# Two gated attention layers: relative-bias softmax, then stick-breaking, with layer norms

A Trainium2 kernel in raw Bass, and a series of changes to it. Each change is traced through the code, then its result is given.

SP streams 132 weight chunks, two halves for each of 66 pairs, through the two places of `raw`. For every half ACT copies the chunk into `w_hi` and DVE writes the remainder into `w_lo`, and PE's `project` sums three products per tile into `acc`. Eight iterations of `body_a` do softmax attention with a relative bias and a sink; an output projection, residual and norm follow, then eight iterations of stick-breaking attention and a last projection and norm. The first and last `body_a` are written out and the middle ones sit in a `Fori`. The engines are ordered only by counting semaphores such as `raw_loaded`, `hi_ready`, `lo_ready`, `half_used`, `tile_full` and `tile_free`, whose thresholds are computed from the pair or iteration number.

## The inputs

The reference program's inputs, by name, type and shape:

~~~text
x: float32 [1, 256, 2048]
meta_tokens: float32 [16, 2048]
rel_bias: float32 [32, 32]
w_in_a: float32 [1, 2048, 4608]
sinks_a: float32 [1, 32]
w_out_a: float32 [1, 2048, 2048]
w_in_b: float32 [1, 2048, 8192]
w_out_b: float32 [1, 2048, 2048]
ln_g: float32 [2, 2048]
ln_b: float32 [2, 2048]
~~~

## The kernel

This version passes the check below. Parts that the changes do not touch are left out, as marked.

~~~python
import numpy as np
import concourse.bass as bass
from concourse import mybir
from contextlib import ExitStack
D = 2048
META = 16
SEQ = 256
T = META + SEQ
BLK = 128
KT = D // 128
HALF = KT // 2
CW = 256
ALPHA = (2.0 * 2) ** 0.25
EPS = 1e-5
NEG = -1e30
A_HD = 64
A_SCALE = A_HD ** -0.5
B_SCALE = 128 ** -0.5
N_BUCKETS = 32
LOC = 384
TAB = LOC + T
SW = 272 + 144 + 16
P_K, P_V, P_Q0 = 0, 1, 2
A_ITERS = 8
P_OUT_A = P_Q0 + 2 * A_ITERS
P_B = P_OUT_A + D // CW
B_ITERS = 8
P_OUT_B = P_B + 4 * B_ITERS
N_PAIRS = P_OUT_B + D // CW
N_CHUNKS = 2 * N_PAIRS
RAW_SLOTS = 2
SPLIT_SLOTS = 4
AHEAD = SPLIT_SLOTS
def trunk(nc, xT, chunks, rel_bias, sinks, onehot, tab_mask, consts, ln_cols, ln_rows, table, out):
    f32, f32r = mybir.dt.float32, mybir.dt.float32r
    ALU, ACT, AX = mybir.AluOpType, mybir.ActivationFunctionType, mybir.AxisListType
    with ExitStack() as ctx:
        def sb(name, shape, dt=f32):
            return ctx.enter_context(nc.sbuf_tensor(name, shape, dt))
        def sem(name):
            return ctx.enter_context(nc.semaphore(name))
# ... lines 42 to 89 left out
        bank = [ctx.enter_context(nc.psum_tensor(f"bank{n}", [128, 512], f32)) for n in range(8)]
# ... lines 91 to 115 left out
        sp_ready, sp_hi_ready, sp_lo_ready = sem("sp_ready"), sem("sp_hi_ready"), sem("sp_lo_ready")
        tail_ready, w_ready, vtb_ready, vb_copied = (sem("tail_ready"), sem("w_ready"), sem("vtb_ready"),
                                                     sem("vb_copied"))
        pvb_done, ob_read, ogb_hi_ready, ogb_lo_ready, gateb_exp = (sem("pvb_done"), sem("ob_read"),
                                                                    sem("ogb_hi_ready"), sem("ogb_lo_ready"),
                                                                    sem("gateb_exp"))
        gate_den, gateb_den, rs_guess = sem("gate_den"), sem("gateb_den"), sem("rs_guess")
        ht_ready, r_ready, rows_loaded = sem("ht_ready"), sem("r_ready"), sem("rows_loaded")
        summed, fin_step, out_ready, stored = sem("summed"), sem("fin_step"), sem("out_ready"), sem("stored")
        block = ctx.enter_context(nc.Block())
        X_GROUP_A, X_GROUP_B = 4, 2
        X_A, X_B = KT // X_GROUP_A, KT // X_GROUP_B
        @block.sync
        def _(sp):
            def load(n, slot):
                sp.dma_start(raw[:, slot, :, :].rearrange("p t c -> p (t c)"), chunks[n]) \
                  .then_inc(raw_loaded[slot], 16)
            for n in range(RAW_SLOTS):
                load(n, n)
# ... lines 135 to 145 left out
        def _(pe):
            mm = nc.tensor.matmul
            def project(P, m_hi, m_lo, cols, x_from=None, between=None, token_major=False):
                for half in range(2):
                    pe.wait_ge(lo_ready, 2 * P + half + 1)
                    slot = 2 * half_slot(P) + half
                    for u in range(2):
                        if half == 0 and not (isinstance(P, int) and P == 0):
                            pe.wait_ge(tile_free[u], P)
                        for k in range(HALF):
                            kt = half * HALF + k
                            if x_from and u == 0 and kt % x_from[1] == 0:
                                pe.wait_ge(x_lo_ready, x_from[0] + kt // x_from[1] + 1)
                            whi, wlo = w_hi[:, slot, k, :], w_lo[:, slot, k, :]
                            if token_major:
                                rows = slice(u * 128, u * 128 + 128)
                                o = acc[u][:, 0:CW]
                                terms = ((m_hi[:, kt, rows], whi), (m_lo[:, kt, rows], whi),
                                         (m_hi[:, kt, rows], wlo))
                            else:
                                wc = slice(u * 128, u * 128 + 128)
                                o = acc[u][:, 0:cols.stop - cols.start]
                                terms = ((whi[:, wc], m_hi[:, kt, cols]), (whi[:, wc], m_lo[:, kt, cols]),
                                         (wlo[:, wc], m_hi[:, kt, cols]))
                            for n, (l, r) in enumerate(terms):
                                last = mm(o, l, r, start=(kt == 0 and n == 0), stop=(kt == KT - 1 and n == 2))
                        if half == 0 and u == 1:
                            last.then_inc(half_used, 1)
                        if half == 1:
                            last.then_inc(tile_full[u], 1)
                    if half == 0 and between:
                        between()
            ALL, SEQ_COLS = slice(0, T), slice(META, T)
# ... lines 179 to 209 left out
            def attend_a(i):
                def turn(c):
                    g = 4 * i + c
                    x, y, t = ptx_bank[c % 2], pty_bank[c % 2], a["t"][:, c, :]
                    pe.wait_ge(probs_ready, 3 * (g + 1))
                    if not (isinstance(i, int) and i == 0) or c >= 2:
                        pe.wait_ge(pt_copied, 2 * (g - 1))
                    nc.tensor.transpose(y[0:16, 0:128], t[:, 0:16], ident[:])
                    nc.tensor.transpose(y[0:16, 128:256], t[:, 272:288], ident[:])
                    nc.tensor.transpose(y[0:16, 256:272], t[0:16, 416:432], ident[0:16, 0:16])
                    nc.tensor.transpose(x[:, 0:128], t[:, 16:144], ident[:])
                    nc.tensor.transpose(x[:, 128:256], t[:, 288:416], ident[:])
                    nc.tensor.transpose(x[:, 256:384], t[:, 144:272], ident[:]).then_inc(pt_ready, 1)
                def value(c):
                    g = 4 * i + c
                    u, base = c // 2, 64 * (c % 2)
                    if c == 0:
                        pe.wait_ge(v_staged, 2 * (i + 1))
                    pe.wait_ge(pt_copied, 2 * (g + 1))
                    x, y = a["ptx"][:, c % 2, :], a["pty"][0:16, c % 2, :]
                    o, cols = o_a[u][base:base + 64, 0:T], slice(base, base + 64)
                    mm(o, a["VM_cur"][0:16, cols], y, start=True, stop=False)
                    mm(o[:, 0:256], a["V_cur"][:, 0, cols], x[:, 0:256], start=False, stop=False)
                    mm(o[:, 0:128], a["V_cur"][:, 1, cols], x[:, 256:384], start=False, stop=True) \
                        .then_inc(pv_done, 1)
                turn(0)
                for c in range(4):
# ... lines 237 to 239 left out
            def body_a(i, last):
                project(P_Q0 + 1 + 2 * i, x_hi, x_lo, ALL)
                if not last:
                    project(P_Q0 + 2 + 2 * i, x_hi, x_lo, ALL)
                attend_a(i)
                if not last:
                    scores_of(i + 1)
# ... lines 247 to 250 left out
            body_a(A_ITERS - 1, True)
            pe.wait_ge(og_lo_ready, KT)
            project(P_OUT_A, og_hi, og_lo, ALL)
            def shift_mean():
                pe.wait_ge(pair_sum, 1)
                mm(bank[2][:, 0:T], mean_w[:], ln["pair"], start=True, stop=True).then_inc(mean_ready, 1)
            project(P_OUT_A + 1, og_hi, og_lo, ALL, between=shift_mean)
            with pe.Fori(1, 4) as j:
                for p in range(2):
                    project(P_OUT_A + 2 * j + p, og_hi, og_lo, ALL)
            pe.wait_ge(c_summed, KT)
            pe.wait_ge(sq_summed, KT)
            mm(bank[2][:, 0:T], mean_w[:], ln["c_sum"], start=True, stop=True).then_inc(mean_ready, 1)
            mm(bank[3][:, 0:T], mean_w[:], ln["sq_sum"], start=True, stop=True).then_inc(mean_ready, 1)
            def scores_b(i):
                for u in range(2):
                    pe.wait_ge(tile_free[u], P_B + 4 * i + 2)
                    z, q, k = z_bank[u], b["q"][:, u, :], b["kT"][:, u, :]
                    if u == 0:
                        pe.wait_ge(w_ready, 3 * i)
                    mm(z[:, 0:256], k[:, 16:144], q, start=True, stop=False)
                    mm(z[:, 256:384], k[:, 144:272], q[:, 128:256], start=False, stop=False)
                    mm(z[:, 0:128], ident_r[:], causal_r[:], start=False, stop=False)
                    mm(z[:, 256:384], ident_r[:], causal_r[:], start=False, stop=True).then_inc(z_ready, 1)
                for u in range(2):
                    m = mm(zM_bank[0:16, u * SEQ:(u + 1) * SEQ], b["kT"][:, u, 0:16], b["q"][:, u, :],
                           start=(u == 0), stop=(u == 1))
                m.then_inc(z_ready, 1)
            def tails(i):
                add = dict(start=False, stop=True, skip_group_check=True)
                for u in range(2):
                    pe.wait_ge(sp_lo_ready, 2 * i + u + 1)
                    for s in (sp_hi[:, u, :], sp_lo[:, u, :]):
                        mm(z_bank[u][:, 256:384], neg_upper_r[:], s[:, 256:384], **add)
                        mm(z_bank[u][:, 0:256], neg_upper_r[:], s[:, 0:256], **add)
                        m = mm(z_bank[u][:, 128:256], neg_ones_r[:], s[:, 256:384], **add)
                    m.then_inc(tail_ready, 1)
                pe.wait_ge(sp_ready, 3 * (i + 1))
                for u in range(2):
                    zm = zM_bank[0:16, u * SEQ:(u + 1) * SEQ]
                    for s in (sp_hi[:, u, :], sp_lo[:, u, :]):
                        mm(zm, neg_ones_r[:, 0:16], s[:, 0:256], **add)
                        mm(zm[:, 128:256], neg_ones_r[:, 0:16], s[:, 256:384], **add)
                    m = mm(zm, neg_upper_m[:], b["spM"][0:16, u, :], **add)
                m.then_inc(tail_ready, 1)
            def turn_values(i):
                for u in range(2):
                    pe.wait_ge(tile_free[u], P_B + 4 * i + 3)
                    if u == 0:
                        pe.wait_ge(ob_read, 2 * i)
                    v, o = b["vT"][:, u, :], o_b[u]
                    nc.tensor.transpose(o[:, 0:128], v[:, 16:144], ident[:])
                    nc.tensor.transpose(o[:, 128:256], v[:, 144:272], ident[:])
                    nc.tensor.transpose(o[0:16, 256:384], v[:, 0:16], ident[:]).then_inc(vtb_ready, 1)
            def attend_b(i):
                pe.wait_ge(w_ready, 3 * (i + 1))
                for u in range(2):
                    pe.wait_ge(vb_copied, 4 * i + 2 * u + 2)
                    o, w = o_b[u], b["w"][:, u, :]
                    mm(o[:, 0:256], b["VM"][0:16, u, :], b["wM"][0:16, u, :], start=True, stop=False)
                    mm(o[:, 0:256], b["V"][:, u, 0:128], w[:, 0:256], start=False, stop=False)
                    mm(o[:, 128:256], b["V"][:, u, 128:256], w[:, 256:384], start=False, stop=True) \
                        .then_inc(pvb_done, 1)
            with pe.Fori(0, B_ITERS) as i:
                P = P_B + 4 * i
                project(P, x_hi, x_lo, SEQ_COLS, x_from=(X_A, X_GROUP_B))
                project(P + 1, x_hi, x_lo, ALL)
                project(P + 2, x_hi, x_lo, ALL, between=lambda: scores_b(i))
                def mid():
                    tails(i)
                    turn_values(i)
                project(P + 3, x_hi, x_lo, SEQ_COLS, between=mid)
                attend_b(i)
            pe.wait_ge(ob_read, 2 * B_ITERS)
            for n in range(8):
                j, tg = n // 4, n % 4
                if n >= 4:
                    pe.wait_ge(r_ready, n - 3)
                for q in range(4):
                    m = nc.tensor.transpose(bank[4 + n % 4][:, q * 128:(q + 1) * 128],
                                            h[:, 4 * tg + q, META + 128 * j:META + 128 * (j + 1)], ident[:])
                m.then_inc(ht_ready, 1)
            pe.wait_ge(ogb_lo_ready, KT)
            with pe.Fori(0, 4) as j:
                for p in range(2):
                    project(P_OUT_B + 2 * j + p, og_hi, og_lo, None, token_major=True)
        def wait_slot_free(eng, P, half):
            if isinstance(P, int) and P < 2:
                return
            eng.wait_ge(half_used if half == 0 else tile_full[1], P - 1)
        @block.scalar
        def _(act):
            A = nc.scalar.activation
# ... lines 344 to 347 left out
            act.dma_start(setup["consts"], consts[:, 0:4, :]).then_inc(setup_loaded, 16)
            act.dma_start(setup["sink"], sinks.to_broadcast([128, A_ITERS * 12])).then_inc(setup_loaded, 16)
            act.dma_start(neg_upper_m[:], consts[0:META, 2, 0:META]).then_inc(setup_loaded, 16)
            act.dma_start(h[:, 8:16, :], xT[:, 8:16, :]).then_inc(x_loaded, 16)
            act.dma_start(ident[:], consts[:, 0, :]).then_inc(consts_loaded, 16)
            act.dma_start(mean_w[:], consts[:, 4, :]).then_inc(consts_loaded, 16)
            act.dma_start(ln_gb[:], ln_cols).then_inc(consts_loaded, 16)
            def split_hi(P, half):
                slot = 2 * half_slot(P) + half
                act.wait_ge(raw_loaded[half], 16 * (P + 1))
                wait_slot_free(act, P, half)
                A(w_hi[:, slot, :, :], raw[:, half, :, :], ACT.Copy).then_inc(hi_ready, 1)
            def evac(P, u, dst, cols, scale=1.0):
                act.wait_ge(tile_full[u], P + 1)
                A(dst, acc[u][:, cols], ACT.Copy, scale=scale).then_inc(tile_free[u], 1)
            def x_part(n):
                act.wait_ge(x_loaded, 32)
                cut = slice(n * X_GROUP_A, (n + 1) * X_GROUP_A)
                A(x_hi[:, cut, :], h[:, cut, :], ACT.Copy).then_inc(x_hi_ready, 1)
            def guess_rstd(y, v, ready, at, done):
                act.wait_ge(ready, at)
                A(y, v, ACT.Ln).then_inc(rs_guess, 1)
                act.wait_ge(rs_guess, done + 1)
                A(y, y, ACT.Exp, scale=-0.5).then_inc(rs_guess, 1)
            x_part(0)
            split_hi(0, 0)
# ... lines 374 to 378 left out
            for n, dst in enumerate((ident_r, causal_r, neg_upper_r, neg_ones_r)):
                A(dst[:], setup["consts"][:, n, :], ACT.Copy).then_inc(consts_ready, 1)
            split_hi(1, 0)
            split_hi(1, 1)
# ... lines 383 to 388 left out
            for u in range(2):
                act.wait_ge(vt_ready, u + 1)
                A(a["V"][:, :, u * 128:(u + 1) * 128],
                  ptx_bank[u][:, 0:256].rearrange("p (a b) -> p a b", b=128), ACT.Copy).then_inc(v_copied, 1)
                A(a["VM"][0:16, u * 128:(u + 1) * 128], ptx_bank[u][0:16, 256:384], ACT.Copy).then_inc(v_copied, 1)
            split_hi(3, 0)
            split_hi(3, 1)
# ... lines 396 to 399 left out
            def body_a(i, last):
                Pg = P_Q0 + 1 + 2 * i
                act.wait_ge(shift_step, 2 * (i + 1))
                for c in range(4):
                    for s, (lo, n, rows) in enumerate(((0, 272, 128), (272, 144, 128), (416, 16, 16))):
                        col = 4 * s + c
                        t = a["t"][0:rows, c, lo:lo + n]
                        A(t, t, ACT.Exp, bias=neg_max[0:rows, col:col + 1],
                          accum_out=row_sum[0:rows, col:col + 1]).then_inc(probs_exp, 1)
                A(sink_exp, sink_shift, ACT.Exp).then_inc(probs_exp, 1)
                for u in range(2):
                    act.wait_ge(tile_full[u], Pg + 1)
                    if not (isinstance(i, int) and i == 0):
                        act.wait_ge(o_read, 2 * i)
                    A(a["gate"][:, u, :], acc[u][:, 0:T], ACT.Exp, scale=-1.0).then_inc(gate_exp, 1)
                split_hi(Pg + 2, 0)
                split_hi(Pg + 2, 1)
# ... lines 417 to 420 left out
                for c in range(4):
                    g = 4 * i + c
                    act.wait_ge(pt_ready, g + 1)
                    if not (isinstance(i, int) and i == 0) or c >= 2:
                        act.wait_ge(pv_done, g - 1)
                    A(a["ptx"][:, c % 2, :], ptx_bank[c % 2][:, 0:384], ACT.Copy).then_inc(pt_copied, 1)
                    A(a["pty"][0:16, c % 2, :], pty_bank[c % 2][0:16, 0:T], ACT.Copy).then_inc(pt_copied, 1)
                for u in range(2):
                    act.wait_ge(o_read, 2 * i + u + 1)
                    A(og_hi[:, 2 * i + u, :], a["og"], ACT.Copy).then_inc(og_hi_ready, 1)
                if not last:
                    split_hi(Pg + 3, 1)
# ... lines 433 to 435 left out
            body_a(A_ITERS - 1, True)
            def out_a(P, t):
                split_hi(P + 2, 0)
                split_hi(P + 2, 1)
                for u in range(2):
                    act.wait_ge(c_ready, t + u + 1)
                    if not (isinstance(t, int) and t == 0):
                        act.wait_ge(sq_summed, t + u - 1)
                    A(ln["sq"][:, u, :], h[:, t + u, :], ACT.Square).then_inc(sq_ready, 1)
            act.wait_ge(mean_ready, 1)
            A(ln["shift"], bank[2][:, 0:T], ACT.Copy, scale=float(D // CW)).then_inc(shift_ready, 1)
            out_a(P_OUT_A, 0)
            out_a(P_OUT_A + 1, 2)
            with act.Fori(1, 4) as j:
                for p in range(2):
                    out_a(P_OUT_A + 2 * j + p, 4 * j + 2 * p)
            guess_rstd(ln["rstd"], ln["var"], ln_step, 6, 0)
            with act.Fori(0, X_B) as n:
                act.wait_ge(normed, n + 1)
# ... lines 455 to 458 left out
                act.wait_ge(affine_ready, 2 * n + 2)
                A(x_hi[:, bass.ds(2 * n, 2), :], h[:, bass.ds(2 * n, 2), :], ACT.Copy).then_inc(x_hi_ready, 1)
            with act.Fori(0, B_ITERS) as i:
                P = P_B + 4 * i
                split_hi(P + 2, 0)
                for u in range(2):
                    evac(P, u, b["q"][:, u, :], slice(0, SEQ), B_SCALE)
                split_hi(P + 2, 1)
                split_hi(P + 3, 0)
                for u in range(2):
                    evac(P + 1, u, b["kT"][:, u, :], slice(0, T))
                split_hi(P + 3, 1)
                split_hi(P + 4, 0)
                parts = [(z_bank[0][:, 0:384], b["w"][:, 0, :]), (z_bank[1][:, 0:384], b["w"][:, 1, :]),
                         (zM_bank[0:16, 0:2 * SEQ], b["wM"][0:16].rearrange("p a b -> p (a b)"))]
                act.wait_ge(pvb_done, 2 * i)
                for n, (z, w) in enumerate(parts):
                    act.wait_ge(z_ready, 3 * i + n + 1)
                    A(w, z, ACT.Abs).then_inc(sp_abs, 1)
                for n, (z, w) in enumerate(parts):
                    act.wait_ge(sp_abs, 3 * i + n + 1)
                    A(w, w, ACT.Exp, scale=-1.0).then_inc(sp_exp, 1)
                for n, (z, w) in enumerate(parts):
                    act.wait_ge(sp_exp, 3 * i + n + 1)
                    A(w, w, ACT.Ln, bias=1.0).then_inc(sp_ln, 1)
                for u in range(2):
                    act.wait_ge(sp_ready, 3 * i + u + 1)
                    A(sp_hi[:, u, :], b["sp"][:, u, :], ACT.Copy).then_inc(sp_hi_ready, 1)
                split_hi(P + 4, 1)
                split_hi(P + 5, 0)
                for n, (z, w) in enumerate(parts):
                    act.wait_ge(tail_ready, 3 * i + n + 1)
                    A(w, z, ACT.Exp).then_inc(w_ready, 1)
                for u in range(2):
                    act.wait_ge(vtb_ready, 2 * i + u + 1)
                    A(b["V"][:, u, :], o_b[u][:, 0:256], ACT.Copy).then_inc(vb_copied, 1)
                    A(b["VM"][0:16, u, :], o_b[u][0:16, 256:384], ACT.Copy).then_inc(vb_copied, 1)
                for u in range(2):
                    act.wait_ge(tile_full[u], P + 3 + 1)
                    A(b["gate"][:, u, :], acc[u][:, 0:SEQ], ACT.Exp, scale=-1.0).then_inc(gateb_exp, 1)
                split_hi(P + 5, 1)
                for u in range(2):
                    act.wait_ge(ob_read, 2 * i + u + 1)
                    A(og_hi[:, 2 * i + u, 0:SEQ], b["og"], ACT.Copy).then_inc(ogb_hi_ready, 1)
            act.wait_ge(ogb_lo_ready, KT)
            act.dma_start(f["gb"], ln_rows.to_broadcast([128, 2, D])).then_inc(rows_loaded, 16)
            for n in range(8):
                j, tg = n // 4, n % 4
                act.wait_ge(ht_ready, n + 1)
                A(f["r"][:, j, tg * 512:(tg + 1) * 512], bank[4 + n % 4][:], ACT.Copy, scale=ALPHA) \
                    .then_inc(r_ready, 1)
            with act.Fori(0, 3) as j:
                for p in range(2):
                    split_hi(P_OUT_B + 2 + 2 * j + p, 0)
# ... lines 513 to 515 left out
        def _(dve):
            V = nc.vector
            def split_lo(P, half):
                slot = 2 * half_slot(P) + half
                dve.wait_ge(raw_loaded[half], 16 * (P + 1))
                dve.wait_ge(hi_ready, 2 * P + half + 1)
                V.tensor_tensor(w_lo[:, slot, :, :], raw[:, half, :, :], w_hi[:, slot, :, :].bitcast(f32),
                                ALU.subtract).then_inc(lo_ready, 1)
            def x_rest(n, cut, first):
                dve.wait_ge(x_hi_ready, first + n + 1)
                V.tensor_tensor(x_lo[:, cut, :], h[:, cut, :], x_hi[:, cut, :].bitcast(f32), ALU.subtract) \
                 .then_inc(x_lo_ready, 1)
# ... lines 528 to 535 left out
            V.tensor_tensor(setup["tab"][0:32, 0:LOC], pty_bank[0][0:32, 0:LOC], setup["mask"][0:32, 0:LOC],
                            ALU.add).then_inc(tab_ready, 1)
            V.tensor_tensor(setup["tab"][0:32, LOC:TAB], pty_bank[1][0:32, 0:T], setup["mask"][0:32, LOC:TAB],
                            ALU.add).then_inc(tab_ready, 1)
            V.tensor_scalar(neg_sink[:], setup["sink"], -1.0, None, ALU.mult).then_inc(sink_ready, 1)
            for P in range(1, 5):
                split_lo(P, 0)
# ... lines 543 to 545 left out
            def body_a(i, last):
# ... lines 547 to 549 left out
                for c in range(4):
                    g = 4 * i + c
                    dve.wait_ge(scores_ready, g + 1)
                    V.tensor_tensor(a["t"][:, c, 0:416], scores[c % 2][:, 0:416], a["bias"][:, c, 0:416],
                                    ALU.add).then_inc(scores_read, 1)
                    V.tensor_tensor(a["t"][0:16, c, 416:432], scores[c % 2][0:16, 416:432],
                                    a["bias"][0:16, c, 416:432], ALU.add).then_inc(scores_read, 1)
                dve.wait_ge(scores_read, 8 * (i + 1))
                for s, (lo, n, rows) in enumerate(((0, 272, 128), (272, 144, 128), (416, 16, 16))):
# ... lines 559 to 561 left out
                sink = neg_sink[:, bass.ds(12 * i, 12)]
                V.scalar_tensor_tensor(neg_max, row_max, -1.0, sink, ALU.mult, ALU.min).then_inc(shift_step, 1)
                dve.wait_ge(shift_step, 2 * i + 1)
                V.tensor_tensor(sink_shift, neg_max, sink, ALU.subtract).then_inc(shift_step, 1)
                for u in range(2):
                    dve.wait_ge(gate_exp, 2 * i + u + 1)
                    V.tensor_scalar(a["gate"][:, u, :], a["gate"][:, u, :], 1.0, None, ALU.add) \
                     .then_inc(gate_den, 1)
                    dve.wait_ge(gate_den, 4 * i + 2 * u + 1)
                    V.reciprocal(a["gate"][:, u, :], a["gate"][:, u, :]).then_inc(gate_den, 1)
                    dve.wait_ge(gate_den, 4 * i + 2 * u + 2)
                    V.tensor_tensor(a["gate"][:, u, :], acc[u][:, 0:T], a["gate"][:, u, :], ALU.mult) \
                     .then_inc(tile_free[u], 1)
                dve.wait_ge(probs_exp, 13 * (i + 1))
                V.tensor_tensor(denom, row_sum, sink_exp, ALU.add).then_inc(norm_step, 1)
                dve.wait_ge(norm_step, 2 * i + 1)
                V.reciprocal(rinv, denom).then_inc(norm_step, 1)
                dve.wait_ge(norm_step, 2 * i + 2)
                for c in range(4):
                    for s, (lo, n, rows) in enumerate(((0, 272, 128), (272, 144, 128), (416, 16, 16))):
                        col = 4 * s + c
                        t = a["t"][0:rows, c, lo:lo + n]
                        V.tensor_scalar(t, t, rinv[0:rows, col:col + 1], None, ALU.mult).then_inc(probs_ready, 1)
                split_lo(Pg + 2, 0)
                split_lo(Pg + 2, 1)
                if not last:
                    split_lo(Pg + 3, 0)
                for u in range(2):
                    dve.wait_ge(pv_done, 4 * i + 2 * u + 2)
                    dve.wait_ge(tile_free[u], Pg + 1)
                    if u or not (isinstance(i, int) and i == 0):
                        dve.wait_ge(og_lo_ready, 2 * i + u)
                    V.tensor_tensor(a["og"], backwards(o_a[u][:, 0:T]), a["gate"][:, u, :], ALU.mult).then_inc(o_read, 1)
                    dve.wait_ge(o_read, 2 * i + u + 1)
                    dve.wait_ge(og_hi_ready, 2 * i + u + 1)
                    V.tensor_tensor(og_lo[:, 2 * i + u, :], a["og"], og_hi[:, 2 * i + u, :].bitcast(f32),
                                    ALU.subtract).then_inc(og_lo_ready, 1)
                if not last:
                    split_lo(Pg + 3, 1)
            body_a(0, False)
            with dve.Fori(1, A_ITERS - 1) as i:
                body_a(i, False)
            body_a(A_ITERS - 1, True)
            def residual(P, u, t):
                dve.wait_ge(tile_full[u], P + 1)
                V.scalar_tensor_tensor(h[:, t, :], h[:, t, :], ALPHA, acc[u][:, 0:T], ALU.mult, ALU.add) \
                 .then_inc(tile_free[u], 1)
                dve.wait_ge(tile_free[u], P + 1)
            def shifted(t):
                V.tensor_tensor(h[:, t, :], h[:, t, :], ln["shift"], ALU.subtract).then_inc(c_ready, 1)
                dve.wait_ge(c_ready, t + 1)
                V.tensor_tensor(ln["c_sum"], ln["c_sum"], h[:, t, :], ALU.add).then_inc(c_summed, 1)
                dve.wait_ge(c_summed, t + 1)
            def squared(t, u):
                dve.wait_ge(sq_ready, t + 1)
                V.tensor_tensor(ln["sq_sum"], ln["sq_sum"], ln["sq"][:, u, :], ALU.add).then_inc(sq_summed, 1)
                dve.wait_ge(sq_summed, t + 1)
            def out_a(P, t):
                for u in range(2):
                    residual(P, u, t + u)
                    shifted(t + u)
                split_lo(P + 2, 0)
                split_lo(P + 2, 1)
                for u in range(2):
                    squared(t + u, u)
            V.memset(ln["c_sum"], 0.0).then_inc(ln_step, 1)
            V.memset(ln["sq_sum"], 0.0).then_inc(ln_step, 1)
            dve.wait_ge(ln_step, 2)
            for u in range(2):
                residual(P_OUT_A, u, u)
            V.tensor_tensor(ln["pair"], h[:, 0, :], h[:, 1, :], ALU.add).then_inc(pair_sum, 1)
            dve.wait_ge(shift_ready, 1)
            for u in range(2):
                shifted(u)
            split_lo(P_OUT_A + 2, 0)
# ... lines 637 to 643 left out
            def rstd(y, v, tmp, step, at, guess_at):
                V.tensor_scalar(v, v, EPS, None, ALU.add).then_inc(step, 1)
                dve.wait_ge(rs_guess, guess_at)
                V.tensor_tensor(tmp, v, y, ALU.mult).then_inc(step, 1)
                dve.wait_ge(step, at + 2)
                V.tensor_tensor(tmp, tmp, y, ALU.mult).then_inc(step, 1)
                dve.wait_ge(step, at + 3)
                V.tensor_scalar(tmp, tmp, -0.5, 1.5, ALU.mult, ALU.add).then_inc(step, 1)
                dve.wait_ge(step, at + 4)
                V.tensor_tensor(y, y, tmp, ALU.mult).then_inc(step, 1)
                dve.wait_ge(step, at + 5)
            dve.wait_ge(mean_ready, 2)
            V.tensor_copy(ln["mu"], bank[2][:, 0:T]).then_inc(ln_step, 1)
            dve.wait_ge(ln_step, 3)
            V.tensor_tensor(ln["mu2"], ln["mu"], ln["mu"], ALU.mult).then_inc(ln_step, 1)
            dve.wait_ge(ln_step, 4)
            dve.wait_ge(mean_ready, 3)
            V.tensor_tensor(ln["var"], bank[3][:, 0:T], ln["mu2"], ALU.subtract).then_inc(ln_step, 1)
            dve.wait_ge(ln_step, 5)
            rstd(ln["rstd"], ln["var"], ln["mu2"], ln_step, 5, 2)
            mu2 = ln["mu"].rearrange("p (a t) -> p a t", a=1).to_broadcast([128, 2, T])
            rs2 = ln["rstd"].rearrange("p (a t) -> p a t", a=1).to_broadcast([128, 2, T])
            with dve.Fori(0, X_B) as n:
                hh = h[:, bass.ds(2 * n, 2), :]
                V.tensor_tensor(hh, hh, mu2, ALU.subtract).then_inc(ln_step, 1)
                dve.wait_ge(ln_step, 11 + n)
                V.tensor_tensor(hh, hh, rs2, ALU.mult).then_inc(normed, 1)
                dve.wait_ge(x_hi_ready, X_A + n + 1)
                V.tensor_tensor(x_lo[:, bass.ds(2 * n, 2), :], hh, x_hi[:, bass.ds(2 * n, 2), :].bitcast(f32),
                                ALU.subtract).then_inc(x_lo_ready, 1)
            with dve.Fori(0, B_ITERS) as i:
                P = P_B + 4 * i
                for p, half in ((2, 0), (2, 1), (3, 0), (3, 1), (4, 0)):
                    split_lo(P + p, half)
                parts = [(z_bank[0][:, 0:384], b["w"][:, 0, :], b["sp"][:, 0, :]),
                         (z_bank[1][:, 0:384], b["w"][:, 1, :], b["sp"][:, 1, :]),
                         (zM_bank[0:16, 0:2 * SEQ], b["wM"][0:16].rearrange("p a b -> p (a b)"),
                          b["spM"][0:16].rearrange("p a b -> p (a b)"))]
                dve.wait_ge(tail_ready, 3 * i)
                for n, (z, w, s) in enumerate(parts):
                    dve.wait_ge(sp_ln, 3 * i + n + 1)
                    V.scalar_tensor_tensor(s, z, 0.0, w, ALU.max, ALU.add).then_inc(sp_ready, 1)
                for u in range(2):
                    dve.wait_ge(sp_hi_ready, 2 * i + u + 1)
                    V.tensor_tensor(sp_lo[:, u, :], b["sp"][:, u, :], sp_hi[:, u, :].bitcast(f32),
                                    ALU.subtract).then_inc(sp_lo_ready, 1)
                for u in range(2):
                    dve.wait_ge(tile_full[u], P + 3)
# ... lines 692 to 694 left out
                for u in range(2):
                    dve.wait_ge(gateb_exp, 2 * i + u + 1)
                    V.tensor_scalar(b["gate"][:, u, :], b["gate"][:, u, :], 1.0, None, ALU.add) \
                     .then_inc(gateb_den, 1)
                    dve.wait_ge(gateb_den, 4 * i + 2 * u + 1)
                    V.reciprocal(b["gate"][:, u, :], b["gate"][:, u, :]).then_inc(gateb_den, 1)
                    dve.wait_ge(gateb_den, 4 * i + 2 * u + 2)
                    V.tensor_tensor(b["gate"][:, u, :], acc[u][:, 0:SEQ], b["gate"][:, u, :], ALU.mult) \
                     .then_inc(tile_free[u], 1)
                split_lo(P + 5, 1)
                for u in range(2):
                    dve.wait_ge(pvb_done, 2 * i + u + 1)
                    dve.wait_ge(tile_free[u], P + 4)
                    dve.wait_ge(ogb_lo_ready, 2 * i + u)
                    V.tensor_tensor(b["og"], o_b[u][:, 0:SEQ], b["gate"][:, u, :], ALU.mult).then_inc(ob_read, 1)
                    dve.wait_ge(ob_read, 2 * i + u + 1)
                    dve.wait_ge(ogb_hi_ready, 2 * i + u + 1)
                    V.tensor_tensor(og_lo[:, 2 * i + u, 0:SEQ], b["og"], og_hi[:, 2 * i + u, 0:SEQ].bitcast(f32),
                                    ALU.subtract).then_inc(ogb_lo_ready, 1)
            dve.wait_ge(r_ready, 8)
            def out_b(j, splits):
                for p in range(2):
                    P = P_OUT_B + 2 * j + p
                    for u in range(2):
                        r = f["r"][:, u, bass.ds(CW * (2 * j + p), CW)]
                        dve.wait_ge(tile_full[u], P + 1)
                        V.tensor_tensor(r, acc[u][:, 0:CW], r, ALU.add).then_inc(tile_free[u], 1)
                        dve.wait_ge(tile_free[u], P + 1)
                        V.bn_stats(bn_out[:, u, 2 * j + p, :], r).then_inc(summed, 1)
                    if splits:
                        split_lo(P + 2, 0)
                        split_lo(P + 2, 1)
            with dve.Fori(0, 3) as j:
                out_b(j, True)
            out_b(3, False)
            dve.wait_ge(summed, KT)
            dve.wait_ge(rows_loaded, 16)
            for u in range(2):
# ... lines 733 to 736 left out
            for u in range(2):
                for c in range(2):
# ... lines 739 to 742 left out
                    dve.wait_ge(fin_step, n + 1)
                    V.tensor_tensor(r, r, f["gb"][:, 0, cut], ALU.mult).then_inc(fin_step, 1)
                    dve.wait_ge(fin_step, n + 2)
                    V.tensor_tensor(r, r, f["gb"][:, 1, cut], ALU.add).then_inc(out_ready, 1)
                    n += 2
        @block.gpsimd
        def _(pool):
# ... lines 750 to 752 left out
            def stage(i, first):
# ... lines 754 to 762 left out
                def hankel(dst, at, rows, cols):
                    src = bass.AP(table, 4 * i * TAB + at, [[1, rows], [TAB, 4], [1, cols]])
                    pool.dma_start(dst, src).then_inc(bias_loaded, 16)
# ... lines 766 to 773 left out
                else:
                    pool.wait_ge(pv_done, 4 * i)
                V4 = a["V"].rearrange("p a (x c) -> p a x c", c=128)
                VM4 = a["VM"].rearrange("p (x c) -> p x c", c=128)
# ... lines 778 to 782 left out
def backwards(ap):
    (p, n), (step, count) = ap.ap
    return bass.AP(ap.tensor, ap.offset + step * (count - 1), [[p, n], [-step, count]])
def half_slot(P):
    if isinstance(P, int):
        return P % 2
    return P.guaranteed_mod_val % 2
def ln_gb_at(ln_gb, n, t):
    return ln_gb[:, n, t:t + 1] if isinstance(t, int) else ln_gb[:, n, bass.ds(t, 1)]
def t5_bucket(d):
    d = np.maximum(d, 0)
    large = 16 + (np.log(np.maximum(d, 1).astype(np.float32) / 16) / np.log(128 / 16) * 16).astype(np.int32)
    return np.where(d < 16, d, np.minimum(large, N_BUCKETS - 1))
def kernel(**inputs):
# ... lines 797 to 830 left out
    arrays = {
# ... lines 832 to 834 left out
        "sinks": np.concatenate([np.tile(sinks[heads[4 * i:4 * i + 4]], 3) for i in range(8)])[None, :],
# ... lines 836 to 843 left out
    aps = {k: nc.dram_tensor(k, v.shape, f32, kind="ExternalInput").ap() for k, v in arrays.items()}
    table = nc.dram_tensor("bias_table", (32, TAB), f32, kind="Internal")
    out = nc.dram_tensor("out", (SEQ, D), f32, kind="ExternalOutput").ap()
# ... lines 847 to 851 left out
~~~

## The check

Each version is built for the chip and then run in the instruction-level simulator with its race detector on. The run must end, and the outputs must be finite and agree with the reference within bounds. A version can fail by a data race (a PSUM bank conflict among them), a semaphore race, a deadlock, NaN or inf, wrong values, a read of memory that it has not written, or a refusal by the build. The simulator fills memory that was never written with NaN and refuses most reads of bytes that still belong to an earlier tile.

## Change 1, to the kernel above

~~~diff
--- before.py
+++ after.py
@@ -288,10 +288,10 @@
                 pe.wait_ge(sp_ready, 3 * (i + 1))
                 for u in range(2):
                     zm = zM_bank[0:16, u * SEQ:(u + 1) * SEQ]
+                    mm(zm, neg_upper_m[:], b["spM"][0:16, u, :], **add)
                     for s in (sp_hi[:, u, :], sp_lo[:, u, :]):
                         mm(zm, neg_ones_r[:, 0:16], s[:, 0:256], **add)
-                        mm(zm[:, 128:256], neg_ones_r[:, 0:16], s[:, 256:384], **add)
-                    m = mm(zm, neg_upper_m[:], b["spM"][0:16, u, :], **add)
+                        m = mm(zm[:, 128:256], neg_ones_r[:, 0:16], s[:, 256:384], **add)
                 m.then_inc(tail_ready, 1)
             def turn_values(i):
                 for u in range(2):
@@ -442,6 +442,8 @@
                     if not (isinstance(t, int) and t == 0):
                         act.wait_ge(sq_summed, t + u - 1)
                     A(ln["sq"][:, u, :], h[:, t + u, :], ACT.Square).then_inc(sq_ready, 1)
+            split_hi(P_OUT_A + 1, 0)
+            split_hi(P_OUT_A + 1, 1)
             act.wait_ge(mean_ready, 1)
             A(ln["shift"], bank[2][:, 0:T], ACT.Copy, scale=float(D // CW)).then_inc(shift_ready, 1)
             out_a(P_OUT_A, 0)
@@ -589,8 +591,6 @@
                 for u in range(2):
                     dve.wait_ge(pv_done, 4 * i + 2 * u + 2)
                     dve.wait_ge(tile_free[u], Pg + 1)
-                    if u or not (isinstance(i, int) and i == 0):
-                        dve.wait_ge(og_lo_ready, 2 * i + u)
                     V.tensor_tensor(a["og"], backwards(o_a[u][:, 0:T]), a["gate"][:, u, :], ALU.mult).then_inc(o_read, 1)
                     dve.wait_ge(o_read, 2 * i + u + 1)
                     dve.wait_ge(og_hi_ready, 2 * i + u + 1)
@@ -624,6 +624,8 @@
                 split_lo(P + 2, 1)
                 for u in range(2):
                     squared(t + u, u)
+            split_lo(P_OUT_A + 1, 0)
+            split_lo(P_OUT_A + 1, 1)
             V.memset(ln["c_sum"], 0.0).then_inc(ln_step, 1)
             V.memset(ln["sq_sum"], 0.0).then_inc(ln_step, 1)
             dve.wait_ge(ln_step, 2)
@@ -705,7 +707,6 @@
                 for u in range(2):
                     dve.wait_ge(pvb_done, 2 * i + u + 1)
                     dve.wait_ge(tile_free[u], P + 4)
-                    dve.wait_ge(ogb_lo_ready, 2 * i + u)
                     V.tensor_tensor(b["og"], o_b[u][:, 0:SEQ], b["gate"][:, u, :], ALU.mult).then_inc(ob_read, 1)
                     dve.wait_ge(ob_read, 2 * i + u + 1)
                     dve.wait_ge(ogb_hi_ready, 2 * i + u + 1)
~~~

The change moves the neg_upper_m matmul first in the zM part of tails, adds split_hi and split_lo calls for P_OUT_A + 1, and removes the og_lo_ready and ogb_lo_ready waits before the og writes. Two things are to be checked: whether a["og"] and b["og"] are rewritten only after their readers finish, and whether each half of P_OUT_A + 1 is split exactly once.

`a["og"]` has no `u` index, so both turns of the loop share it. In DVE's `body_a(0, False)`, turn u = 0 ends with the subtract into `og_lo[:, 2 * i + u, :]`, which reads `a["og"]` and raises `og_lo_ready` to 1. Turn u = 1 then writes `a["og"]`.

Between the two stand `dve.wait_ge(pv_done, 4 * i + 2 * u + 2)`, 4 counts from PE, and `dve.wait_ge(tile_free[u], Pg + 1)`, 4 counts, the last from DVE's gate multiply ahead of the subtract. Neither counts the subtract; the deleted wait for `og_lo_ready` at 1 did. The earlier `og_hi_ready` wait covers only ACT's read. The Trainium skill's Vector engine page calls the gap between two instructions no data-visibility fence, so issue order does not stand in for completion. The write races with the read, and `b["og"]` loses its wait in the same way.

Pair 19 is already split by `body_a(7)`, where Pg + 2 = 19, so the added calls split it a second time. Those calls come after `body_a(7)`, and the `og` race is met in `body_a(0)`.

Verdict: it fails with a data race.

Result: the version failed with a data race.

~~~text
RaceCondition: Single-core race (core 0)
WRITE(work) without proper synchronization with prior op READ(work) which is DVE instruction #56, but this WRITE is only synchronized with DVE instructions through #55.
Prior Instruction I-3149 : DVE TensorTensor wait:S[og_hi_ready]>=1 out=[dt.float32r@og_lo_set:[[4352, 128], [1, 272]]] in=[dt.float32@work_set+1088:[[8192, 128], [1, 272]], dt.float32@og_hi_set:[[4352, 128], [1, 272]]] op=AluOpType.subtract  update:S[og_lo_ready]++1
Current Instruction I-3152 : DVE TensorTensor wait:S[tile_free1]>=4 out=[dt.float32@work_set+1088:[[8192, 128], [1, 272]]] in=[dt.float32@bank3_set+271:[[512, 128], [-1, 272]], dt.float32@work_set+816:[[8192, 128], [1, 272]]] op=AluOpType.mult  update:S[o_read]++1
~~~

## Change 2, to the kernel above

~~~diff
--- before.py
+++ after.py
@@ -288,10 +288,10 @@
                 pe.wait_ge(sp_ready, 3 * (i + 1))
                 for u in range(2):
                     zm = zM_bank[0:16, u * SEQ:(u + 1) * SEQ]
+                    mm(zm, neg_upper_m[:], b["spM"][0:16, u, :], **add)
                     for s in (sp_hi[:, u, :], sp_lo[:, u, :]):
                         mm(zm, neg_ones_r[:, 0:16], s[:, 0:256], **add)
-                        mm(zm[:, 128:256], neg_ones_r[:, 0:16], s[:, 256:384], **add)
-                    m = mm(zm, neg_upper_m[:], b["spM"][0:16, u, :], **add)
+                        m = mm(zm[:, 128:256], neg_ones_r[:, 0:16], s[:, 256:384], **add)
                 m.then_inc(tail_ready, 1)
             def turn_values(i):
                 for u in range(2):
~~~

The change issues the neg_upper_m matmul before the neg_ones_r matmuls in the zM part of tails and takes m from the last neg_ones_r matmul. Two things are to be checked: whether every matmul into zm, in the new order, adds onto the scores already in zM_bank, and whether the third tail_ready increment sits on the last matmul that writes zM_bank.

`scores_b` fills `zM_bank[0:16]` with `start=(u == 0)`. By the Trainium skill's PSUM page that first matmul clears the bits of the whole bank in its quadrant and sets those of columns 0 to 255. The u = 1 matmul finds columns 256 to 511 clear, overwrites them and sets them. All 512 columns are then set, and each of the ten zM matmuls in `tails` carries `start=False` from `add`, so `neg_upper_m` in front adds onto the scores too. Its operand `b["spM"]` is the third part under `sp_ready`, and `pe.wait_ge(sp_ready, 3 * (i + 1))` stands above the loop.

`m` is now reassigned in the inner loop and ends as u = 1, `s` = `sp_lo`, into `zm[:, 128:256]`, the last of the ten. The skill's TensorE page says matmuls complete in program order, so the third `tail_ready` increment, 3 * i + 3, covers all ten. ACT waits for exactly that count with n = 2 before `Exp` reads `zM_bank`. DVE waits for `tail_ready` at 3 * i before rewriting `b["spM"]`, by which time every read from the previous iteration is done.

Verdict: it passes the check.

Result: the version passed the check.

## Change 3, to the kernel above

This one passes the check and is taken as given; later changes start from it.

~~~diff
--- before.py
+++ after.py
@@ -122,6 +122,7 @@
         gate_den, gateb_den, rs_guess = sem("gate_den"), sem("gateb_den"), sem("rs_guess")
         ht_ready, r_ready, rows_loaded = sem("ht_ready"), sem("r_ready"), sem("rows_loaded")
         summed, fin_step, out_ready, stored = sem("summed"), sem("fin_step"), sem("out_ready"), sem("stored")
+        PT_A, PV_A, O_A = 2 * 4 * A_ITERS, 4 * A_ITERS, 2 * A_ITERS
         block = ctx.enter_context(nc.Block())
         X_GROUP_A, X_GROUP_B = 4, 2
         X_A, X_B = KT // X_GROUP_A, KT // X_GROUP_B
~~~

## Change 4, on top of change 3

~~~diff
--- before.py
+++ after.py
@@ -268,7 +268,7 @@
                     pe.wait_ge(tile_free[u], P_B + 4 * i + 2)
                     z, q, k = z_bank[u], b["q"][:, u, :], b["kT"][:, u, :]
                     if u == 0:
-                        pe.wait_ge(w_ready, 3 * i)
+                        pe.wait_ge(pt_copied, PT_A + 3 * i)
                     mm(z[:, 0:256], k[:, 16:144], q, start=True, stop=False)
                     mm(z[:, 256:384], k[:, 144:272], q[:, 128:256], start=False, stop=False)
                     mm(z[:, 0:128], ident_r[:], causal_r[:], start=False, stop=False)
@@ -298,20 +298,20 @@
                 for u in range(2):
                     pe.wait_ge(tile_free[u], P_B + 4 * i + 3)
                     if u == 0:
-                        pe.wait_ge(ob_read, 2 * i)
+                        pe.wait_ge(o_read, O_A + 2 * i)
                     v, o = b["vT"][:, u, :], o_b[u]
                     nc.tensor.transpose(o[:, 0:128], v[:, 16:144], ident[:])
                     nc.tensor.transpose(o[:, 128:256], v[:, 144:272], ident[:])
                     nc.tensor.transpose(o[0:16, 256:384], v[:, 0:16], ident[:]).then_inc(vtb_ready, 1)
             def attend_b(i):
-                pe.wait_ge(w_ready, 3 * (i + 1))
+                pe.wait_ge(pt_copied, PT_A + 3 * (i + 1))
                 for u in range(2):
                     pe.wait_ge(vb_copied, 4 * i + 2 * u + 2)
                     o, w = o_b[u], b["w"][:, u, :]
                     mm(o[:, 0:256], b["VM"][0:16, u, :], b["wM"][0:16, u, :], start=True, stop=False)
                     mm(o[:, 0:256], b["V"][:, u, 0:128], w[:, 0:256], start=False, stop=False)
                     mm(o[:, 128:256], b["V"][:, u, 128:256], w[:, 256:384], start=False, stop=True) \
-                        .then_inc(pvb_done, 1)
+                        .then_inc(pv_done, 1)
             with pe.Fori(0, B_ITERS) as i:
                 P = P_B + 4 * i
                 project(P, x_hi, x_lo, SEQ_COLS, x_from=(X_A, X_GROUP_B))
@@ -322,7 +322,7 @@
                     turn_values(i)
                 project(P + 3, x_hi, x_lo, SEQ_COLS, between=mid)
                 attend_b(i)
-            pe.wait_ge(ob_read, 2 * B_ITERS)
+            pe.wait_ge(o_read, O_A + 2 * B_ITERS)
             for n in range(8):
                 j, tg = n // 4, n % 4
                 if n >= 4:
@@ -331,7 +331,7 @@
                     m = nc.tensor.transpose(bank[4 + n % 4][:, q * 128:(q + 1) * 128],
                                             h[:, 4 * tg + q, META + 128 * j:META + 128 * (j + 1)], ident[:])
                 m.then_inc(ht_ready, 1)
-            pe.wait_ge(ogb_lo_ready, KT)
+            pe.wait_ge(og_lo_ready, O_A + KT)
             with pe.Fori(0, 4) as j:
                 for p in range(2):
                     project(P_OUT_B + 2 * j + p, og_hi, og_lo, None, token_major=True)
@@ -472,7 +472,7 @@
                 split_hi(P + 4, 0)
                 parts = [(z_bank[0][:, 0:384], b["w"][:, 0, :]), (z_bank[1][:, 0:384], b["w"][:, 1, :]),
                          (zM_bank[0:16, 0:2 * SEQ], b["wM"][0:16].rearrange("p a b -> p (a b)"))]
-                act.wait_ge(pvb_done, 2 * i)
+                act.wait_ge(pv_done, PV_A + 2 * i)
                 for n, (z, w) in enumerate(parts):
                     act.wait_ge(z_ready, 3 * i + n + 1)
                     A(w, z, ACT.Abs).then_inc(sp_abs, 1)
@@ -489,7 +489,7 @@
                 split_hi(P + 5, 0)
                 for n, (z, w) in enumerate(parts):
                     act.wait_ge(tail_ready, 3 * i + n + 1)
-                    A(w, z, ACT.Exp).then_inc(w_ready, 1)
+                    A(w, z, ACT.Exp).then_inc(pt_copied, 1)
                 for u in range(2):
                     act.wait_ge(vtb_ready, 2 * i + u + 1)
                     A(b["V"][:, u, :], o_b[u][:, 0:256], ACT.Copy).then_inc(vb_copied, 1)
@@ -499,9 +499,9 @@
                     A(b["gate"][:, u, :], acc[u][:, 0:SEQ], ACT.Exp, scale=-1.0).then_inc(gateb_exp, 1)
                 split_hi(P + 5, 1)
                 for u in range(2):
-                    act.wait_ge(ob_read, 2 * i + u + 1)
-                    A(og_hi[:, 2 * i + u, 0:SEQ], b["og"], ACT.Copy).then_inc(ogb_hi_ready, 1)
-            act.wait_ge(ogb_lo_ready, KT)
+                    act.wait_ge(o_read, O_A + 2 * i + u + 1)
+                    A(og_hi[:, 2 * i + u, 0:SEQ], b["og"], ACT.Copy).then_inc(og_hi_ready, 1)
+            act.wait_ge(og_lo_ready, O_A + KT)
             act.dma_start(f["gb"], ln_rows.to_broadcast([128, 2, D])).then_inc(rows_loaded, 16)
             for n in range(8):
                 j, tg = n // 4, n % 4
@@ -590,8 +590,6 @@
                 for u in range(2):
                     dve.wait_ge(pv_done, 4 * i + 2 * u + 2)
                     dve.wait_ge(tile_free[u], Pg + 1)
-                    if u or not (isinstance(i, int) and i == 0):
-                        dve.wait_ge(og_lo_ready, 2 * i + u)
                     V.tensor_tensor(a["og"], backwards(o_a[u][:, 0:T]), a["gate"][:, u, :], ALU.mult).then_inc(o_read, 1)
                     dve.wait_ge(o_read, 2 * i + u + 1)
                     dve.wait_ge(og_hi_ready, 2 * i + u + 1)
@@ -625,6 +623,8 @@
                 split_lo(P + 2, 1)
                 for u in range(2):
                     squared(t + u, u)
+            split_lo(P_OUT_A + 1, 0)
+            split_lo(P_OUT_A + 1, 1)
             V.memset(ln["c_sum"], 0.0).then_inc(ln_step, 1)
             V.memset(ln["sq_sum"], 0.0).then_inc(ln_step, 1)
             dve.wait_ge(ln_step, 2)
@@ -706,7 +706,6 @@
                 for u in range(2):
                     dve.wait_ge(pvb_done, 2 * i + u + 1)
                     dve.wait_ge(tile_free[u], P + 4)
-                    dve.wait_ge(ogb_lo_ready, 2 * i + u)
                     V.tensor_tensor(b["og"], o_b[u][:, 0:SEQ], b["gate"][:, u, :], ALU.mult).then_inc(ob_read, 1)
                     dve.wait_ge(ob_read, 2 * i + u + 1)
                     dve.wait_ge(ogb_hi_ready, 2 * i + u + 1)
~~~

The change moves second-phase waits and increments on PE and ACT onto pt_copied, pv_done, o_read, og_hi_ready and og_lo_ready, removes two DVE waits before the og writes, and adds split_lo calls for P_OUT_A + 1. Two things are to be checked: whether each half of P_OUT_A + 1 raises lo_ready exactly once, and whether every second-phase wait has increments that reach its threshold.

`body_a(7)` has Pg = 17 and runs `split_lo(Pg + 2, 0)` and `split_lo(Pg + 2, 1)` on pair 19. The added calls split 19 again, so its halves give `lo_ready` four increments instead of two. In the second phase `attend_b` now raises `pv_done`, while DVE still has `dve.wait_ge(pvb_done, 2 * i + u + 1)`, a count of 1 that no increment feeds. Both are faults, but both lie after the eight `body_a` turns.

DVE's `body_a(0, False)` comes earlier. Turn u = 0 ends with the subtract into `og_lo`, which reads `a["og"]`; turn u = 1 writes the same `a["og"]`, which has no `u` index. Between them remain `pv_done` at 4, raised by PE, and `tile_free[1]` at Pg + 1 = 4, raised by DVE's gate multiply before the subtract.

Only `og_lo_ready` reports the subtract, and the wait for it at 1 is deleted. The Trainium skill's Vector engine page gives no data-visibility fence between neighbouring instructions, so the write is unordered against the read, a data race in the first iteration.

Verdict: it fails with a data race.

Result: the version failed with a data race.

~~~text
RaceCondition: Single-core race (core 0)
WRITE(work) without proper synchronization with prior op READ(work) which is DVE instruction #56, but this WRITE is only synchronized with DVE instructions through #55.
Prior Instruction I-3155 : DVE TensorTensor wait:S[og_hi_ready]>=1 out=[dt.float32r@og_lo_set:[[4352, 128], [1, 272]]] in=[dt.float32@work_set+1088:[[8192, 128], [1, 272]], dt.float32@og_hi_set:[[4352, 128], [1, 272]]] op=AluOpType.subtract  update:S[og_lo_ready]++1
Current Instruction I-3158 : DVE TensorTensor wait:S[tile_free1]>=4 out=[dt.float32@work_set+1088:[[8192, 128], [1, 272]]] in=[dt.float32@bank3_set+271:[[512, 128], [-1, 272]], dt.float32@work_set+816:[[8192, 128], [1, 272]]] op=AluOpType.mult  update:S[o_read]++1
~~~
